# A change to a kernel

A Trainium2 kernel in raw Bass. Each change is traced through the code before it is run; then its result is given, and at the end why.

## The inputs

From the reference program:

~~~python
D_MODEL = 2048
BATCH = 1
SEQ = 256
DEPTH = 2
N_A_LAYERS = DEPTH // 2
N_B_LAYERS = DEPTH - N_A_LAYERS
RWKV_HEAD = 64
RWKV_HEADS = D_MODEL // RWKV_HEAD
D_DECAY_LORA = max(32, int(round(1.8 * D_MODEL ** 0.5 / 32)) * 32)
D_AAA_LORA = max(32, int(round(1.8 * D_MODEL ** 0.5 / 32)) * 32)
D_GATE_LORA = max(32, int(round(0.6 * D_MODEL ** 0.8 / 32)) * 32)
GN_EPS = 64e-5
MOBA_HEAD_DIM = 128
MOBA_HEADS = D_MODEL // MOBA_HEAD_DIM
MOBA_BLOCK = 256
MOBA_TOPK = 3
MOBA_Q_CHUNK = 32
NEG = -1e30
D_FF = ((8 * D_MODEL // 3 + 255) // 256) * 256
ALPHA = (2 * DEPTH) ** 0.25
BETA = (8 * DEPTH) ** -0.25
LN_EPS = 1e-5
kernel_name = "yoco_rwkv7_moba_deepnorm"
_drawn_inputs = setup_inputs
def setup_inputs(seed: int = 0) -> dict:
    key = jax.random.key(seed)
    ks = iter(jax.random.split(key, 40))
    f32 = jnp.float32
    D, F, H, N = D_MODEL, D_FF, RWKV_HEADS, RWKV_HEAD
    A, Bn = N_A_LAYERS, N_B_LAYERS
    HD = MOBA_HEADS * MOBA_HEAD_DIM
    def dense(shape, fan_in, scale=1.0):
        return jax.random.normal(next(ks), shape, f32) * (scale * fan_in ** -0.5)
    def noise(shape, s):
        return jax.random.normal(next(ks), shape, f32) * s
    ratio = jnp.arange(D, dtype=f32) / (D - 1)
    w0_base = -6.0 + 5.0 * ratio ** 0.85 + 0.5
    return {
        "x": jax.random.normal(next(ks), (BATCH, SEQ, D), f32),
        "a_mix": jax.random.uniform(next(ks), (A, 6, D), f32, 0.1, 0.9),
        "a_w_r": dense((A, D, D), D),
        "a_w_k": dense((A, D, D), D),
        "a_w_v": dense((A, D, D), D),
        "a_w_o": dense((A, D, D), D, BETA),
        "a_w0": w0_base[None, :] + noise((A, D), 0.1),
        "a_w1": dense((A, D, D_DECAY_LORA), D, 0.1),
        "a_w2": dense((A, D_DECAY_LORA, D), D_DECAY_LORA, 0.1),
        "a_a0": noise((A, D), 0.1),
        "a_a1": dense((A, D, D_AAA_LORA), D, 0.1),
        "a_a2": dense((A, D_AAA_LORA, D), D_AAA_LORA, 0.1),
        "a_g1": dense((A, D, D_GATE_LORA), D),
        "a_g2": dense((A, D_GATE_LORA, D), D_GATE_LORA),
        "a_k_k": 0.85 + noise((A, D), 0.02),
        "a_k_a": 1.0 + noise((A, D), 0.02),
        "a_r_k": -0.04 + noise((A, H, N), 0.02),
        "a_lnx_w": 1.0 + noise((A, D), 0.02),
        "a_lnx_b": noise((A, D), 0.02),
        "kv_w_k": dense((D, HD), D),
        "kv_w_v": dense((D, HD), D),
        "b_w_q": dense((Bn, D, HD), D),
        "b_w_o": dense((Bn, HD, D), HD, BETA),
        "ffn_w_gate": dense((DEPTH, D, F), D),
        "ffn_w_up": dense((DEPTH, D, F), D),
        "ffn_w_down": dense((DEPTH, F, D), F, BETA),
        "ln1_w": 1.0 + noise((DEPTH, D), 0.02),
        "ln1_b": noise((DEPTH, D), 0.02),
        "ln2_w": 1.0 + noise((DEPTH, D), 0.02),
        "ln2_b": noise((DEPTH, D), 0.02),
    }
def setup_inputs(seed=0):
    import zlib
    import numpy as np
    out = dict(_drawn_inputs(seed))
    spreads = {}
    factors = {'a_w1': 8.0,
     'a_w2': 8.0,
     'a_a0': 5.771,
     'a_a1': 8.0,
     'a_a2': 8.0,
     'a_k_k': 8.0,
     'a_k_a': 8.0,
     'a_r_k': 7.811,
     'a_lnx_w': 8.0,
     'a_lnx_b': 8.0}
    for name, (base, spread) in spreads.items():
        noise = np.random.default_rng([zlib.crc32(name.encode()), seed]).standard_normal(out[name].shape)
        drawn = base * np.exp(spread * noise) if base else spread * noise
        out[name] = __import__('jax').numpy.asarray(drawn.astype(out[name].dtype))
    for name, factor in factors.items():
        out[name] = (out[name] * factor).astype(out[name].dtype)
    return out
~~~

## The kernel

This version passes the check below. Parts that the changes do not touch are left out, as marked.

~~~python
from contextlib import ExitStack
import numpy as np
import concourse.bass as bass
from concourse import mybir
F32 = mybir.dt.float32
F32R = mybir.dt.float32r
ALU = mybir.AluOpType
ACT = mybir.ActivationFunctionType
AX = mybir.AxisListType
P = 128
D = 2048
T = 256
TT = T // P
KT = D // P
NB = 512
NJ = D // NB
# ... lines 17 to 19 left out
KC = 2
# ... lines 21 to 27 left out
LR = 96
# ... lines 29 to 46 left out
    {"inner1": 4, "outer1": 2, "inner2": 2, "state1": 2, "inner3": 2, "outer3": 2, "inner4": 2, "outer4": 2, "inner5": 2},
)
WHOLE = 4
ZOUT = [(0, ch) for ch in range(WHOLE, 7)] + [(1, ch) for ch in range(7)] + [(0, 7), (1, 7)]
ZMADE = {4: 1, 5: 2, 6: 3, 0: 4, 1: 5, 2: 6, 3: 7, 7: 8}
STEPS = 8
# ... lines 53 to 58 stand in the diff
LN_EPS = 1e-5
GN_EPS = 64e-5
NEG = -1e30
SCALE = float(P) ** -0.5
DECAY = float(np.exp(-0.5))
C_ID, C_TI, C_IND, C_I64, C_LM, C_AR, C_CAP = np.cumsum(
    [0, P, P, 2, CHUNK, LEVELS * CHUNK, 2 * CHUNK]).tolist()
C_END = C_CAP + 3 * P
def constants():
# ... lines 68 to 71 left out
    c[:, C_ID:C_ID + P] = s == t
# ... lines 73 to 98 left out
class Count:
    def __init__(self, sem):
        self.sem, self.base, self.n = sem, 0, 0
    def up(self, ins):
        ins.then_inc(self.sem, 1)
# ... lines 104 to 113 left out
def trunk(nc, x, rows, rwkv_rows, lora, w, consts, ln_rows, y):
    with ExitStack() as ctx:
        def sem(name):
            return ctx.enter_context(nc.semaphore(name))
        def sb(name, shape, dt=F32, stack=ctx):
            return stack.enter_context(nc.sbuf_tensor(name, shape, dt))
# ... lines 120 to 125 left out
        nsmall = sb("nsmall", [P, 48])
# ... lines 127 to 139 left out
        ident = sb("ident", [P, P])
        mixT = sb("mixT", [P, 6 * KT])
        lnT = sb("lnT", [P, 2 * 2 * 2 * KT])
        pad_big = sb("pad_big", [P, 32])
        with ExitStack() as early:
            big = sb("big", [P, 124 * 256], stack=early)
# ... lines 146 to 150 left out
        ps = ctx.enter_context(nc.psum_tensor("ps", [P, 8, NB], F32))
        def carve(base, at, *shape):
            n = int(np.prod(shape))
            v = base[:, at:at + n]
            if len(shape) == 1:
                return v
            names = "abcd"[:len(shape)]
            return v.rearrange(f"p ({' '.join(names)}) -> p {' '.join(names)}", **{q: n for q, n in zip(names[:-1], shape[:-1])})
        KB = 256
        K_ = carve(big, 0, TT, D)
        L_ = carve(big, 16 * KB, TT, D)
        hw = carve(big, 32 * KB, T)
        ha = carve(big, 33 * KB, T)
        hg = carve(big, 34 * KB, 2, T)
        mtmp = carve(big, 36 * KB, 2, KC, T)
        R_ = carve(big, 40 * KB, TT, D)
        KN_ = carve(big, 56 * KB, TT, D)
        A_ = carve(big, 72 * KB, TT, D)
        xT = carve(big, 88 * KB, KT, T + 1)
        V_ = carve(big, 88 * KB, TT, D)
        xxT = carve(big, 104 * KB + KB // 2, KT, T)
        LK = big[:, 16 * KB:96 * KB].rearrange("p (n x) -> p n x", n=2)
        rowsn = carve(big, 121 * KB, P)
        rowsl = carve(big, 122 * KB, P)
        xn = K_
# ... lines 176 to 181 stand in the diff
        def tmp(place, *shape):
            n = int(np.prod(shape))
            p = places[place]
            p[1] += n
            assert p[1] <= p[2], place
            return carve(p[0], p[1] - n, *shape)
        masks = carve(big, 121 * KB, C_CAP - C_TI)
# ... lines 189 to 199 left out
        S = tmp("a2t", 2, 3, CHUNK)
        PC = carve(pad_ring, 0, 3, 2, 4)
        y_sq = carve(big, 32 * KB, TT, 2 * P)
        parb, parw = carve(a2t, 28 * KB, 2, 2 * P), carve(a2t, 30 * KB, 2, 2 * P)
        g2p = [tmp("rec2", 2, 2 * P) for _ in range(3)]
        E = carve(big, 36 * KB, 2, TT, 2 * P)
        BH = (A_, K_)
        rk = carve(big, 32 * KB, NB)
        ntmp = carve(big, 36 * KB, TT, NB)
        zf = carve(big, 104 * KB + KB // 2, WHOLE * KC, T)
        rawf = raw[:].rearrange("p s k n -> p s (k n)").rearrange("p s (k n) -> p s k n", k=FK)
        H = carve(common, 0, TT, D)
        Zn = carve(common, 16 * KB, TT, D)
        hF = carve(a2t, KT * T, KT, T)
        gtmp = carve(common, 32 * KB, TT, NB)
        wb = carve(big, 40 * KB, 2, D)
        wb_last = carve(a2t, 0, 2, D)
        land = carve(big, 88 * KB, PLAIN, KC, NB)
# ... lines 218 to 220 left out
        held_hi = [spare[:, 0], spare[:, 2], done_k[0], carve(held, 32 * KB, KC, NB)]
        held_lo = [spare[:, 1], spare[:, 3], done_k[1], done[:, :, KC * NB:KC * NB + NB]]
        Kn = carve(big, 40 * KB, TT, D)
        Vn = carve(big, 56 * KB, TT, D)
        Qn = carve(big, 72 * KB, TT, D)
        okept = carve(big, 88 * KB, KEPT, 2, T)
        QKT = [carve(big, (100 + 4 * n) * KB, 2, 4 * P) for n in range(2)]
        Sm = [carve(big, (108 + 3 * n) * KB, 2, 3 * P) for n in range(2)]
        PT = [carve(big, (114 + 3 * n) * KB, 2, 3 * P) for n in range(2)]
        cap = carve(big, 120 * KB, 3 * P)
        raw_landed = [sem(f"raw_landed{s}") for s in range(RING)]
# ... lines 232 to 239 stand in the diff
            sem(n) for n in ("lmix_done", "lora1_made", "lora1_copied", "ones_set", "lora2_made", "lora2_copied"))
        mix_done, mixhi_done, act_ready = sem("mix_done"), sem("mixhi_done"), sem("act_ready")
        dve_step = sem("dve_step")
        masks_in, h0_in, wb_in, cap_in = (sem(n) for n in ("masks_in", "h0_in", "wb_in", "cap_in"))
        cum_made, cum_read, decay_done, nat_done = (sem(n) for n in ("cum_made", "cum_read", "decay_done", "nat_done"))
        ix_set, iz_made, iz_set, ixt_made, ixt_set, first_set, moved = (
            sem(n) for n in ("ix_set", "iz_made", "iz_set", "ixt_made", "ixt_set", "first_set", "moved"))
        y_centred, y_squared = sem("y_centred"), sem("y_squared")
        names = ("tr_made arT_set bkT_set g_made g_set av_made av_set uhw_made uhw_set "
                 "post_made s_made s_set y_made y_set")
        lq = [{n: sem(f"lane{s}_{n}") for n in names.split()} for s in range(2)]
        zz_done, idle_set, y_normed, pool_step = (sem(n) for n in ("zz_done", "idle_set", "y_normed", "pool_step"))
        parb_in, parw_in = ([sem(f"{n}{s}") for s in range(2)] for n in ("parb_in", "parw_in"))
        g2_in = [sem(f"g2_in{s}") for s in range(3)]
        bonus_set, last_z = sem("bonus_set"), sem("last_z")
        npar_in, rk_in, sq_asked, sq_done = (sem(n) for n in ("npar_in", "rk_in", "sq_asked", "sq_done"))
        fill_landed = [sem(f"fill_landed{s}") for s in range(RING)]
        fill_used, fill_copied = sem("fill_used"), sem("fill_copied")
        ix_turned, xt_kept = sem("ix_turned"), sem("xt_kept")
        nk_done = sem("nk_done")
        gate_made, gate_kept = sem("gate_made"), sem("gate_kept")
        z_tr, z_tr_done = sem("z_tr"), sem("z_tr_done")
        zt_kept, zhi_done, w_used = sem("zt_kept"), sem("zhi_done"), sem("w_used")
        tile_done = sem("tile_done")
        xhat_done, ln_tr, ln_aff, ln_hi, h_done = (sem(n) for n in ("xhat_done", "ln_tr", "ln_aff", "ln_hi", "h_done"))
        h_tr, hhi_done, hlo_done = (sem(n) for n in ("h_tr", "hhi_done", "hlo_done"))
        qk_tr, qkt_set, s_made, nm_set, p_set, p_normed, pt_made, pt_set, o_made, o_kept, ohi_set, olo_set, s_read = (
            sem(n) for n in ("qk_tr", "qkt_set", "s_made", "nm_set", "p_set", "p_normed", "pt_made", "pt_set", "o_made", "o_kept", "ohi_set", "olo_set", "s_read"))
        y_out = sem("y_out")
        block = ctx.enter_context(nc.Block())
        @block.sync
        def _(sp):
            def chunk(c, s, src):
                if not isinstance(c, int) or c >= RING:
                    sp.wait_ge(split_done, c - (RING - 1))
                sp.dma_start(raw[:, s], src.rearrange("(k p) n -> p k n", p=P)).then_inc(raw_landed[s], 16)
            def stream(c0, mats, kt, col):
                for n, m in enumerate(mats):
# ... lines 278 to 280 left out
            def stream_first(c0, m, done):
                for ch in range(CJ):
                    rows = m[ch * KC * P:(ch + 1) * KC * P, 0:NB]
                    if c0 + ch in LANDED:
                        s = ch % RING
                        sp.wait_ge(raw_landed[s], (c0 // RING + 1) * 16)
                        sp.wait_ge(chunk_used, done)
                        sp.dma_start(land[:, ch - RING], rows.rearrange("(k p) n -> p k n", p=P)).then_inc(raw_landed[s], 16)
                    else:
                        chunk(c0 + ch, ch % RING, rows)
            def stream_next(c0, m, cs):
                for ch in range(CJ):
                    rows = m[ch * KC * P:(ch + 1) * KC * P, cs]
                    if ch < PLAIN:
                        sp.wait_ge(chunk_used, c0 - CJ + ch + 1)
                        sp.wait_ge(raw_landed[ch], ((c0 + ch) // RING) * 16)
                        sp.dma_start(raw[:, ch], rows.rearrange("(k p) n -> p k n", p=P)).then_inc(raw_landed[ch], 16)
                    else:
                        chunk(c0 + ch, ch % RING, rows)
            def blocks(c0, mats, kt, n, n0=0):
                per = len(mats) * kt // KC
                if per % RING:
                    with sp.Fori(0, n // 2) as i:
                        for b in range(2):
                            for j in range(kt // KC):
                                c = b * (kt // KC) + j
                                chunk(i * (2 * per) + (c0 + c), c % RING,
                                      mats[0][j * KC * P:(j + 1) * KC * P, bass.ds(i * (2 * NB) + (n0 + b) * NB, NB)])
                else:
                    with sp.Fori(0, n) as i:
                        stream(i * per + c0, mats, kt, bass.ds(i * NB + n0 * NB, NB))
# ... lines 312 to 319 stand in the diff
            blocks(PH["proj"][0] + NJ * CJ, [w["r"]], KT, NJ)
            blocks(PH["proj"][0] + 2 * NJ * CJ, [w["v"]], KT, SOLID)
            def load_g2(g):
                if g >= 3:
                    sp.wait_ge(gate_made, g - 2)
                sp.dma_start(g2p[g % 3], lora["g2"][:, g * 2 * P:(g + 1) * 2 * P].rearrange("(k p) n -> p k n", p=P)).then_inc(g2_in[g % 3], 16)
            for n in range(LATE * KT // FK):
                if n == RING:
                    sp.wait_ge(chunk_used, PH["wo"][0])
# ... lines 329 to 331 left out
                cs = slice((EARLY + n // (KT // FK)) * 2 * P, (EARLY + n // (KT // FK) + 1) * 2 * P)
                if n < RING:
                    sp.wait_ge(split_done, PH["wo"][0] - RING + n + 1)
                else:
                    sp.wait_ge(fill_used, n - RING + 1)
                sp.dma_start(rawf[:, s], w["v"][ch * FK * P:(ch + 1) * FK * P, cs].rearrange("(k p) n -> p k n", p=P)).then_inc(fill_landed[s], 16)
            for g in range(3, GROUPS):
                load_g2(g)
            for g in range(WHOLE):
                sp.wait_ge(fill_used, LATE * KT // FK - RING + g + 1)
                sp.dma_start(raw[:, g], w["o"][g * KC * P:(g + 1) * KC * P, 0:NB].rearrange("(k p) n -> p k n", p=P)).then_inc(fill_landed[g], 16)
            for e, (b, ch) in enumerate(ZOUT):
                if e < RING:
                    sp.wait_ge(w_used, e + 1)
# ... lines 346 to 348 left out
            stream_next(PH["up0"][0] + CJ, w["up"][0], slice(0, NB))
# ... lines 350 to 352 left out
            stream_next(PH["kvq"][0] + CJ, w["kv_k"], slice(NB, 2 * NB))
            blocks(PH["kvq"][0] + 2 * CJ, [w["kv_k"]], KT, NJ - 2, 2)
            for n, m in enumerate(("kv_v", "q")):
                blocks(PH["kvq"][0] + (n + 1) * NJ * CJ, [w[m]], KT, NJ)
            for e, (b, ch) in enumerate(OUT):
# ... lines 358 to 360 left out
            stream_next(PH["up1"][0] + CJ, w["up"][1], slice(0, NB))
# ... lines 362 to 364 left out
            for t in range(TT):
                for b in range(NJ):
                    cs = slice(b * NB, (b + 1) * NB)
                    sp.wait_ge(h_done, 3 * TT + t * NJ + b + 1)
                    sp.dma_start(yv[:, t, cs], Zn[:, t, cs]).then_inc(y_out, 16)
            sp.wait_ge(y_out, 16 * TT * NJ)
        @block.gpsimd
        def _(pool):
            xv = x[0].rearrange("(t p) d -> p t d", p=P)
            nc.gpsimd.memset(idle[:], 0.0).then_inc(idle_set, 1)
            pool.wait_ge(idle_set, 1)
# ... lines 376 to 388 stand in the diff
                nc.gpsimd.dma_start(dst[LR:LR + 1], lora[bias]).then_inc(wa2_in, 16)
            pool.wait_ge(rows_made, 2)
            nc.gpsimd.dma_start(masks, consts[:, C_TI:C_CAP]).then_inc(masks_in, 16)
            pool.wait_ge(lora1_made, 3)
            nc.gpsimd.dma_start(R_, rwkv_rows[0:2].partition_broadcast(P)).then_inc(npar_in, 16)
            pool.wait_ge(lora2_made, 2 * NJ)
# ... lines 395 to 398 left out
            def load_row(dst, row, g, landed):
                nc.gpsimd.dma_start(dst[:, g % 2], rwkv_rows[row, g * 2 * P:(g + 1) * 2 * P].partition_broadcast(P)).then_inc(landed[g % 2], 16)
# ... lines 401 to 412 left out
            def naturals(g):
                cs = slice(g * 2 * P, (g + 1) * 2 * P)
                Pi, Pn, Pe = E[:, 0], E[:, 1], L_[:, :, cs]
# ... lines 416 to 424 left out
            def bonus(g):
                cs = slice(g * 2 * P, (g + 1) * 2 * P)
# ... lines 427 to 433 left out
            def finish(g):
                yv, vv, gv = (m[:, :, g * 2 * P:(g + 1) * 2 * P] for m in (R_, KN_, L_))
# ... lines 436 to 474 left out
            nc.gpsimd.dma_start(cap, consts[:, C_CAP:C_END]).then_inc(cap_in, 16)
# ... lines 476 to 481 left out
        def _(pe):
            mm, tr = nc.tensor.matmul, nc.tensor.transpose
            def chunk(c, ch, parity, kt, hi, lo):
                s = (ch + (CF * parity if kt == FT else 0)) % RING
                pe.wait_ge(split_done, c + (ch + 1))
                for k2 in range(KC):
                    k = ch * KC + k2
                    for t in range(TT):
                        o, tok = ps[:, 2 * parity + t, :], slice(t * P, (t + 1) * P)
                        mm(o, hi[:, k, tok], whi[:, s, k2, :], start=(k == 0), stop=False)
                        mm(o, hi[:, k, tok], wlo[:, s, k2, :], start=False, stop=False)
                        last = mm(o, lo[:, k, tok], whi[:, s, k2, :], start=False, stop=(k == kt - 1))
                last.then_inc(chunk_used, 1)
            def job(c, u, parity, kt, hi, lo):
                pe.wait_ge(bank_free[parity], u + 1)
                for ch in range(kt // KC):
                    chunk(c, ch, parity, kt, hi, lo)
            def last_job(c, u, kt, hi, lo):
                per = kt // KC
                kept = 2 * RING if c + per == CHUNKS else RING
                pe.wait_ge(bank_free[1], u + 1)
                for ch in range(per - kept):
                    chunk(c, ch, 1, kt, hi, lo)
                for t in range(TT):
                    tok = slice(t * P, (t + 1) * P)
                    for ch in range(per - kept, per):
# ... lines 508 to 511 left out
                        for k2 in range(KC):
                            k = ch * KC + k2
                            mm(ps[:, 2 + t, :], hi[:, k, tok], wh[:, k2, :], start=False, stop=False)
                            mm(ps[:, 2 + t, :], hi[:, k, tok], wl[:, k2, :], start=False, stop=False)
                            last = mm(ps[:, 2 + t, :], lo[:, k, tok], wh[:, k2, :], start=False, stop=(k == kt - 1))
# ... lines 517 to 523 left out
            def first_job(c, u, ready, ready0):
                pe.wait_ge(bank_free[0], u + 1)
                for ch in range(CJ):
                    pe.wait_ge(ready, ready0 + ch + 1)
                    chunk(c, ch, 0, KT, ahi, alo)
            def jobs(c0, j0, n, kt, hi, lo):
                per = kt // KC
# ... lines 531 to 575 stand in the diff
            def at(g, a, h):
                return (4 * g + 2 * a + h) * HD
            def columns(g, a, h):
                return slice(at(g, a, h), at(g, a, h) + HD)
            def decays(g):
                cs = slice(g * 2 * P, (g + 1) * 2 * P)
# ... lines 582 to 584 left out
                mm(ps[:, 4], tri_i, L_[:, :, cs], start=True, stop=True)
                for a in range(2):
                    for t in range(TT):
                        last = mm(ps[:, 6, 4 * a + 2 * t:4 * a + 2 * t + 2], L_[:, t, (2 * g + a) * P:(2 * g + a + 1) * P], ind, start=True, stop=True)
                last.then_inc(cum_made, 1)
            def transposes_of(g):
                for a, q in enumerate(lq):
# ... lines 592 to 595 left out
                    pairs = slice((2 * g + a) * P, (2 * g + a + 1) * P)
                    arT = A_of(a).rearrange("p (n u t c) -> p n t u c", n=2, u=2, t=TT)
                    bkT = B_of(a).rearrange("p (n t c) -> p n t c", n=2, t=TT)
                    for t in range(TT):
                        tr(arT[:, 0, t], KN_[:, t, pairs], ident[:])
                        tr(arT[:, 1, t], R_[:, t, pairs], ident[:])
                    for n in range(2):
                        for t in range(TT):
                            last = tr(bkT[:, n, t], BH[n][:, t, pairs], ident[:])
                    last.then_inc(q["tr_made"], 1)
            def products(g, a):
# ... lines 607 to 609 left out
                for x in range(2):
                    for t in range(TT):
                        for u in range(2):
                            for h in range(2):
                                last = mm(ps[half(u), 4 + 2 * a + h, (x * TT + t) * P:(x * TT + t + 1) * P], BK[half(h), a, x, t, half(u)],
# ... lines 615 to 757 left out
            def out_parts(n):
                for _ in range(n):
                    g, k2, t = part[0] // 4, part[0] // 2 % 2, part[0] % 2
# ... lines 761 to 822 left out
                    values(s + 1)
                if s + 2 < GROUPS:
                    decays(s + 2)
            for n in range(3):
                c, j = n * NJ * CJ, n * NJ
                first_job(c, j // 2, act_ready, n * (KT // KC))
# ... lines 829 to 834 stand in the diff
            for b in range(2):
                pe.wait_ge(bank_free[b], 6)
            transposes_of(0)
            fill(6)
            for a in range(2):
                products(0, a)
# ... lines 841 to 869 left out
            def z_chunk(e):
                b, ch = ZOUT[e]
                if ch == 0:
                    pe.wait_ge(bank_free[b], j // 2 + 1)
                pe.wait_ge(z_tr_done, ZMADE[ch])
                pe.wait_ge(split_done, c + e + 1)
                for k2 in range(KC):
                    k = ch * KC + k2
                    for t in range(TT):
                        o, tok, s = ps[:, 2 * b + t, :], slice(t * P, (t + 1) * P), e % RING
                        mm(o, ahi[:, k, tok], whi[:, s, k2, :], start=(b == 1 and k == 0), stop=False)
                        mm(o, ahi[:, k, tok], wlo[:, s, k2, :], start=False, stop=False)
                        last = mm(o, alo[:, k, tok], whi[:, s, k2, :], start=False, stop=(k == KT - 1))
# ... lines 883 to 888 left out
            def normed_job(n, name):
# ... lines 890 to 909 left out
                pe.wait_ge(bank_free[0], j // 2 + 1)
# ... lines 911 to 921 left out
            def ffn(layer):
                c0, j0 = PH[f"up{layer}"]
                u0 = layer * FB
                def h_transposes(i):
                    pe.wait_ge(bank_free[1], i + (j0 // 2 + 2 - u0))
# ... lines 927 to 938 left out
                pe.wait_ge(bank_free[0], j // 2 + 1)
# ... lines 940 to 952 left out
            def heads_tr(i):
                pe.wait_ge(bank_free[i // 2 % 2], (j + i // 2) // 2 + 2)
# ... lines 955 to 990 left out
            def out_chunk(e):
                b, ch = OUT[e]
                if ch == 0:
                    pe.wait_ge(bank_free[b], PH["ao"][1] // 2 + 1)
                pe.wait_ge(olo_set, ch + 1)
                pe.wait_ge(split_done, PH["ao"][0] + e + 1)
                for k2 in range(KC):
                    k = ch * KC + k2
                    for t in range(TT):
# ... lines 1000 to 1002 left out
                        last = mm(o, alo[:, k, tok], whi[:, s, k2, :], start=False, stop=(k == KT - 1))
                last.then_inc(chunk_used, 1)
            def linear(p, n):
                b, ch = p // 2 + 1, p % 2 * 4 + n
                if ch == 0:
                    pe.wait_ge(bank_free[b % 2], (j + b) // 2 + 1)
# ... lines 1009 to 1040 left out
        def _(act):
            A = nc.scalar.activation
            def split_hi(c, u, n):
                for ch in range(n):
                    s = (c + ch if isinstance(c, int) else ch) % RING
                    act.wait_ge(raw_landed[s], ((c + ch) // RING + 1 if isinstance(c, int) else u + ch // RING + 1) * 16)
                    src = raw[:, s]
                    if isinstance(c, int) and c + ch in LANDED:
                        src = land[:, LANDED[c + ch]]
                        act.wait_ge(chunk_used, c + ch - LANDED[c + ch] - RING)
# ... lines 1051 to 1063 stand in the diff
            act.wait_ge(lora1_made, 1)
            A(hw[0:LR], ps[0:LR, 4, 0:T], ACT.Tanh).then_inc(lora1_copied, 1)
# ... lines 1066 to 1082 stand in the diff
                        split_hi(i * (2 * CJ) + (c0 + b * CJ + RING), i * (2 * CJ // RING) + (c0 + b * CJ + RING) // RING, CJ)
                        act.wait_ge(chunk_used, i * (2 * CJ) + (c0 + (b + 1) * CJ))
                        nc.scalar.copy(dst[:, :, bass.ds(i * (2 * NB) + (col + b * NB), NB)], ps[:, 2 * b:2 * b + 2, :]).then_inc(bank_free[b], 1)
            def decays(g):
                act.wait_ge(cum_made, g + 1)
                act.wait_ge(nk_done, NJ)
# ... lines 1089 to 1091 left out
                A(PC[:, g % 3].rearrange("p l c -> p (l c)"), ps[:, 6, 0:8], ACT.Exp)
                A(E[:, 0], ci, ACT.Exp)
                A(E[:, 1], ci, ACT.Exp, scale=-1.0).then_inc(cum_read, 1)
            def own_decays(g):
                cs = slice(g * 2 * P, (g + 1) * 2 * P)
                A(L_[:, :, cs], L_[:, :, cs], ACT.Exp, scale=DECAY).then_inc(decay_done, 1)
            def evacuate(c0, b, dst):
                act.wait_ge(chunk_used, c0 + (b + 1) * CJ)
                nc.scalar.copy(dst[:, :, b * NB:(b + 1) * NB], ps[:, 2 * (b % 2):2 * (b % 2) + 2, :]).then_inc(bank_free[b % 2], 1)
            def square(n):
                act.wait_ge(sq_asked, n + 1)
                A(ntmp, KN_[:, :, n * NB:(n + 1) * NB], ACT.Square).then_inc(sq_done, 1)
            def project_first(n, dst, squares):
                for b in range(NJ - 1 if n < 2 else SOLID):
# ... lines 1106 to 1114 left out
                    evacuate(n * NJ * CJ, b, dst)
                if n < 2:
                    c = (n * NJ + NJ - 1) * CJ + RING
                    for g in range(CJ):
                        split_hi(c + g, (c + g) // RING, 1)
                        if g:
                            operand_hi(n + 1, g - 1)
                    operand_hi(n + 1, CJ - 1)
                    evacuate(n * NJ * CJ, NJ - 1, dst)
# ... lines 1124 to 1126 left out
            act.wait_ge(bank_free[0], 6)
            act.wait_ge(bank_free[1], 6)
            def turned(g, a):
# ... lines 1130 to 1135 left out
                nc.scalar.copy(BK[:, a], ps[:, 5 + 2 * a].rearrange("p (n t c) -> p n t c", n=2, t=TT)).then_inc(q["bkT_set"], 1)
# ... lines 1137 to 1139 left out
            def value_part(g, a):
                q = lq[a]
                act.wait_ge(q["av_made"], g + 1)
                dst = L_[:, :, (2 * g + a) * P:(2 * g + a + 1) * P].rearrange("p t (h c) -> p h t c", h=2)
                src = ps[:, 5 + 2 * a, 0:2 * P].rearrange("p (h t c) -> p h t c", h=2, t=TT)
                (nc.scalar.copy(dst, src) if a else move(dst, src)).then_inc(q["av_set"], 1)
            def outer(g, l, aside=None):
                act.wait_ge(ixt_made, 5 * g + l)
                if l < 5:
                    nc.scalar.copy(XT[g % 2][:, 0], ps[:, 0, T:2 * T]).then_inc(xt_kept, 1)
# ... lines 1150 to 1153 left out
                else:
                    nc.scalar.copy(XT[g % 2][:, 0], ps[:, 0, T:2 * T])
                    nc.scalar.copy(XT[g % 2][:, 1], ps[:, 2, 0:T]).then_inc(ixt_set, 1)
            def keep(g):
                act.wait_ge(fill_used, (g - EARLY + 1) * (KT // FK))
                nc.scalar.copy(V_[:, :, g * 2 * P:(g + 1) * 2 * P], ps[:, 3, :].rearrange("p (t c) -> p t c", t=TT)).then_inc(fill_copied, 1)
# ... lines 1160 to 1162 left out
            def squares(g):
                act.wait_ge(y_centred, g + 1)
                A(y_sq, R_[:, :, g * 2 * P:(g + 1) * 2 * P], ACT.Square).then_inc(y_squared, 1)
            def solutions(g, a):
# ... lines 1167 to 1169 left out
                (nc.scalar.copy(UHW[:, a], src) if a else move(UHW[:, a], src)).then_inc(q["uhw_set"], 1)
# ... lines 1171 to 1176 left out
            def keep_gate(g):
                act.wait_ge(gate_made, g + 1)
                nc.scalar.copy(L_[:, :, g * 2 * P:(g + 1) * 2 * P], ps[:, 3, :].rearrange("p (t c) -> p t c", t=TT)).then_inc(gate_kept, 1)
            def keep_zt(g, bank):
                act.wait_ge(z_tr, g + 1)
                nc.scalar.copy(zf[:, KC * g:KC * (g + 1)], ps[:, bank, :].rearrange("p (k t) -> p k t", k=KC)).then_inc(zt_kept, 1)
# ... lines 1183 to 1241 left out
            def z_hi(g, src):
# ... lines 1243 to 1245 left out
                nc.scalar.copy(ahi[:, k], src).then_inc(zhi_done, 1)
# ... lines 1247 to 1266 left out
            def norm_affine(n, c0):
# ... lines 1268 to 1281 left out
                nc.scalar.copy(whi[:, PLAIN], raw[:, PLAIN]).then_inc(hi_done, 1)
                affine(1)
            def held_out():
                act.wait_ge(bank_free[0], (PH["down1"][1] + NJ - 2) // 2 + 2)
                for ch in range(CHUNKS - 2 * RING, CHUNKS):
# ... lines 1287 to 1290 left out
                    nc.scalar.copy(whi[:, s] if late else held_hi[ch - CHUNKS + 2 * RING], raw[:, s]).then_inc(hi_done, 1)
            def ffn(layer):
                c0, _ = PH[f"up{layer}"]
                u0 = layer * FB
                def hidden_hi(i, f0):
                    act.wait_ge(h_tr, i + 1)
                    A(hThi[:, f0, :], ps[:, 4:6, :].rearrange("p a (k t) -> p (a k) t", k=2), ACT.Copy).then_inc(hhi_done, 1)
                split_hi(c0 + RING, c0 // RING + 1, CJ)
                act.wait_ge(chunk_used, c0 + CJ)
                A(gtmp, ps[:, 0:2, :], ACT.Silu).then_inc(bank_free[0], 1)
                split_hi(c0 + RING + CJ, c0 // RING + 1 + CJ // RING, CJ)
                act.wait_ge(h_done, (1 if layer == 0 else 3) * TT)
                with act.Fori(0, FB - 1) as i:
# ... lines 1304 to 1308 left out
                    A(gtmp, ps[:, 0:2, :], ACT.Silu).then_inc(bank_free[0], 1)
# ... lines 1310 to 1319 left out
            for b in range(2):
# ... lines 1321 to 1324 left out
                nc.scalar.copy(Kn[:, :, b * NB:(b + 1) * NB], ps[:, 2 * b:2 * b + 2, :]).then_inc(bank_free[b], 1)
# ... lines 1326 to 1328 left out
            def keep_q(b):
                act.wait_ge(chunk_used, q0 + (b + 1) * CJ)
                nc.scalar.copy(Qn[:, :, b * NB:(b + 1) * NB], ps[:, 2 * (b % 2):2 * (b % 2) + 2, :]).then_inc(bank_free[b % 2], 1)
            def probs(i):
                sm, mx = Sm[i % 2], asm[i % 2]
# ... lines 1334 to 1338 left out
            def keep_pt(i):
                act.wait_ge(pt_made, i + 1)
                nc.scalar.copy(PT[i % 2], ps[:, 4:6, 0:3 * P]).then_inc(pt_set, 1)
            def keep_out(i):
                act.wait_ge(o_made, i + 1)
                if i < KEPT:
                    nc.scalar.copy(okept[:, i], ps[:, 6:8, 0:T]).then_inc(o_kept, 1)
                    return
                act.wait_ge(chunk_used, min(PH["ao"][0], PH["ao"][0] - CJ + i + 1))
                nc.scalar.copy(ahi[:, 2 * i:2 * i + 2], ps[:, 6:8, 0:T]).then_inc(ohi_set, 1)
            def hand_over(i):
                act.wait_ge(chunk_used, PH["ao"][0] - CJ + i + 1)
                nc.scalar.copy(ahi[:, 2 * i:2 * i + 2], okept[:, i]).then_inc(ohi_set, 1)
# ... lines 1352 to 1385 left out
        def _(dve):
# ... lines 1387 to 1391 left out
            def rsqrt_seed(dst, src, t):
                I32 = mybir.dt.int32
                then(V.tensor_scalar(t.bitcast(I32), src.bitcast(I32), 1, None, ALU.logical_shift_right))
                then(V.tensor_scalar(dst.bitcast(I32), t.bitcast(I32), -1.0, float(0x5F3759DF), ALU.mult, ALU.add))
            def newton(dst, src, t):
                then(V.tensor_tensor(t, dst, dst, ALU.mult))
                then(V.scalar_tensor_tensor(out=t, in0=t, scalar=-0.5, in1=src, op0=ALU.mult, op1=ALU.mult))
                then(V.scalar_tensor_tensor(out=dst, in0=t, scalar=1.5, in1=dst, op0=ALU.add, op1=ALU.mult))
            def rsqrt(dst, src, t):
                rsqrt_seed(dst, src, t)
                for _ in range(3):
                    newton(dst, src, t)
            def split_lo(c, n, s0=0):
                for ch in range(n):
                    s = (s0 + ch) % RING
                    dve.wait_ge(hi_done, c + (ch + 1))
                    src = land[:, LANDED[c + ch]] if isinstance(c, int) and c + ch in LANDED else raw[:, s]
                    V.tensor_tensor(wlo[:, s], src, whi[:, s].bitcast(F32), ALU.subtract).then_inc(split_done, 1)
# ... lines 1410 to 1429 stand in the diff
                    dve.wait_ge(chunk_used, n * NJ * CJ - CJ + g + 1)
                if n < 2 and (g >= 2 or n):
                    dve.wait_ge(act_ready, n * (KT // KC) + g - 1)
                for k2 in range(KC):
                    k = g * KC + k2
                    ins = mixed(xxT[:, k] if n == 2 else mtmp[:, g % 2, k2], m, k)
                ins.then_inc(mix_done, 1)
            def tail(n, g):
                dve.wait_ge(mixhi_done, n * (KT // KC) + g + 1)
                V.tensor_tensor(alo[:, g * KC:(g + 1) * KC], xxT[:, g * KC:(g + 1) * KC] if n == 2 else mtmp[:, g % 2],
                                ahi[:, g * KC:(g + 1) * KC].bitcast(F32), ALU.subtract).then_inc(act_ready, 1)
            def normalise(n, part):
                cs = slice(n * NB, (n + 1) * NB)
                kn, b_, k_ = (m[:, :, cs] for m in (KN_, A_, K_))
                k_k, k_a = (bcast_row(R_[:, j, cs]) for j in range(2))
                nr = [nsmall[:, 16 * j:16 * (j + 1)] for j in range(3)]
# ... lines 1446 to 1450 left out
                if part == 0:
                    dve.wait_ge(bank_free[n % 2], 2 + n // 2)
# ... lines 1453 to 1455 left out
                elif part == 1:
# ... lines 1457 to 1463 left out
                elif part == 2:
                    then(V.scalar_tensor_tensor(out=ntmp, in0=b_, scalar=1.0, in1=k_a, op0=ALU.subtract, op1=ALU.mult))
# ... lines 1466 to 1469 left out
            def bonus(n):
                cs = slice(n * NB, (n + 1) * NB)
                dve.wait_ge(bank_free[n % 2], 4 + n // 2)
# ... lines 1473 to 1560 left out
            def group_norm(i, part):
# ... lines 1562 to 1572 left out
                elif part == 1:
                    V.tensor_tensor(heads(yv), heads(yv), per_head(gsm[:, 1]), ALU.subtract).then_inc(y_centred, 1)
# ... lines 1575 to 1639 left out
            def z_lo(g, src):
                k = slice(g * KC, (g + 1) * KC)
                dve.wait_ge(zhi_done, ZMADE[g])
                V.tensor_tensor(alo[:, k], src, ahi[:, k].bitcast(F32), ALU.subtract).then_inc(z_tr_done, 1)
# ... lines 1644 to 1671 left out
            def residual(c0, kt, n):
# ... lines 1673 to 1681 left out
                for b in range(NJ):
                    for ch in range(at, ends[b]):
# ... lines 1684 to 1687 left out
                        V.tensor_tensor(wl, raw[:, s], wh.bitcast(F32), ALU.subtract).then_inc(split_done, 1)
# ... lines 1689 to 1695 left out
                    V.scalar_tensor_tensor(out=Zn[:, :, cs], in0=H[:, :, cs], scalar=ALPHA, in1=ps[:, 2 * (b % 2):2 * (b % 2) + 2, :],
                                           op0=ALU.mult, op1=ALU.add).then_inc(bank_free[b % 2], 1)
                    dve.wait_ge(bank_free[b % 2], (c_jobs[n] + b) // 2 + 2)
                    for t in range(TT):
                        V.bn_stats(stats[:, t, b, :], Zn[:, t, cs])
            def last_block(c0, kt, n, t):
# ... lines 1702 to 1713 left out
                else:
                    ins.then_inc(bank_free[1], 1)
                    dve.wait_ge(bank_free[1], (c_jobs[n] + NJ - 1) // 2 + 2)
# ... lines 1717 to 1729 left out
            def centred(t, b):
                cs = slice(b * NB, (b + 1) * NB)
                V.tensor_scalar(Zn[:, t, cs], Zn[:, t, cs], mv[:, t, 0:1], rstd[:, t:t + 1], ALU.subtract, ALU.mult).then_inc(xhat_done, 1)
            def split_act(n, g):
# ... lines 1734 to 1736 left out
                V.tensor_tensor(alo[:, k], hF[:, k], ahi[:, k].bitcast(F32), ALU.subtract).then_inc(ln_hi, 1)
# ... lines 1738 to 1764 left out
            def ffn(layer):
                c0, j0 = PH[f"up{layer}"]
                u0 = layer * FB
                def multiply(c_end, up_seen):
                    dve.wait_ge(bank_free[0], up_seen)
                    dve.wait_ge(chunk_used, c_end)
                    V.tensor_tensor(gtmp, gtmp, ps[:, 2:4, :], ALU.mult).then_inc(bank_free[1], 1)
                def hidden_lo(i, f0):
                    dve.wait_ge(hhi_done, i + 1)
                    V.tensor_tensor(hTlo[:, f0, :], ps[:, 4:6, :].rearrange("p a (k t) -> p (a k) t", k=2),
                                    hThi[:, f0, :].bitcast(F32), ALU.subtract).then_inc(hlo_done, 1)
# ... lines 1776 to 1800 left out
            def maxima(i):
                sm, mx = Sm[i % 2], asm[i % 2][:, 0]
# ... lines 1803 to 1809 left out
                V.tensor_scalar(mx, mx, NEG / SCALE, -SCALE, ALU.max, ALU.mult).then_inc(nm_set, 1)
# ... lines 1811 to 1817 left out
            def out_lo(i):
                dve.wait_ge(ohi_set, i + 1)
                V.tensor_tensor(alo[:, 2 * i:2 * i + 2], okept[:, i] if i < KEPT else ps[:, 6:8, 0:T],
                                ahi[:, 2 * i:2 * i + 2].bitcast(F32), ALU.subtract).then_inc(olo_set, 1)
# ... lines 1822 to 1851 left out
            for t in range(TT):
                last_block(PH["down1"][0], FT, 3, t)
                for b in range(NJ):
                    cs = slice(b * NB, (b + 1) * NB)
                    V.scalar_tensor_tensor(out=Zn[:, t, cs], in0=Zn[:, t, cs], scalar=mv[:, t, 0:1], in1=wb_last[:, 0, cs],
                                           op0=ALU.subtract, op1=ALU.mult).then_inc(xhat_done, 1)
# ... lines 1858 to 1863 left out
def kernel(**inputs):
# ... lines 1865 to 1874 left out
    rows = give("mix_rows", i["a_mix"][0].reshape(6 * KT, P))
    rwkv_rows = give("rwkv_rows", np.stack([i["a_k_k"][0], i["a_k_a"][0], i["a_r_k"][0].reshape(D), i["a_lnx_w"][0], i["a_lnx_b"][0]]))
    lora = {m: give("lora_" + m, i["a_" + m][0]) for m in ("w1", "w2", "a1", "a2", "g1", "g2")}
# ... lines 1878 to 1886 left out
~~~

## The check

Each version is built for the chip and then run in the instruction-level simulator with its race detector on. The run must end, and the outputs must be finite and agree with the reference within bounds. A version can fail by a data race, a semaphore race, a deadlock, NaN or inf, wrong values, a read of memory that it has not written, or a refusal by the build. The simulator fills memory that was never written with NaN and refuses most reads of bytes that still belong to an earlier tile.

## Change 1, to the kernel above

~~~diff
--- before.py
+++ after.py
@@ -53,6 +53,8 @@
 KEPT = 4
 OUT = [(0, ch) for ch in range(6)] + [(1, ch) for ch in range(6)] + [(0, 6), (0, 7), (1, 6), (1, 7)]
 LEVELS = 6
+RING2 = KT // 2
+LORA_BANKS = (4, 2, 6)
 HEADS = 16
 DEPTH = 2
 ALPHA = float((2 * DEPTH) ** 0.25)
@@ -176,6 +178,8 @@
         w1 = carve(big, 56 * KB, KT, LR)
         a1 = carve(big, 62 * KB, KT, LR)
         g1 = carve(big, 40 * KB, KT, LG)
+        mix_w, mix_g = carve(big, 16 * KB, RING2, T), carve(big, 24 * KB, RING2, T)
+        mix_a = carve(big, 72 * KB, KT, T)
         w2 = carve(big, 0, D)
         a2 = carve(big, 8 * KB, D)
         places = {"a2t": [a2t, 0, 28 * KB], "rec2": [rec2, 0, 8192]}
@@ -232,8 +236,9 @@
         hi_done, split_done, chunk_used = sem("hi_done"), sem("split_done"), sem("chunk_used")
         bank_free = [sem("bank_free0"), sem("bank_free1")]
         x_in = [sem(f"x_in{b}") for b in range(NJ)]
-        rows_in, g1_in, wa2_in, id_in = (sem(n) for n in ("rows_in", "g1_in", "wa2_in", "id_in"))
-        wa1_in = [sem("w1_in"), sem("a1_in")]
+        rows_in, lnrows_in, wa2_in, id_in = (sem(n) for n in ("rows_in", "lnrows_in", "wa2_in", "id_in"))
+        lora1_in = [sem(f"lora1_in{q}") for q in range(NJ)]
+        lora1_step = sem("lora1_step")
         xt_made, xt_copied, xx_done, rows_made = (
             sem(n) for n in ("xt_made", "xt_copied", "xx_done", "rows_made"))
         lmix_done, lora1_made, lora1_copied, ones_set, lora2_made, lora2_copied = (
@@ -312,8 +317,10 @@
             xv = x[0].rearrange("(t p) d -> p t d", p=P)
             for b in range(NJ):
                 cs = slice(b * NB, (b + 1) * NB)
+                if b:
+                    sp.wait_ge(x_in[b - 1], 16)
                 sp.dma_start(xn[:, :, cs], xv[:, :, cs]).then_inc(x_in[b], 16)
-            sp.wait_ge(wa1_in[1], 16)
+            sp.wait_ge(lora1_in[NJ - 1], 48)
             stream(0, [w["k"]], KT, slice(0, NB))
             for b in range(1, NJ):
                 stream(b * CJ, [w["k"]], KT, slice(b * NB, (b + 1) * NB))
@@ -376,13 +383,12 @@
             def wait_aside(k, ready, value):
                 pool.wait_ge(ready, value)
                 nc.gpsimd.tensor_tensor(idle[:, k:k + 1], idle[:, 0:1], idle[:, 0:1], ALU.mult)
-            nc.gpsimd.dma_start(ident[:], consts[:, C_ID:C_ID + P]).then_inc(id_in, 16)
-            nc.gpsimd.dma_start(rowsn[0:6 * KT], rows).then_inc(rows_in, 16)
-            nc.gpsimd.dma_start(rowsl, ln_rows.rearrange("a b n (k p) -> (a b n k) p", p=P)).then_inc(rows_in, 16)
-            pool.wait_ge(x_in[1], 16)
-            nc.gpsimd.dma_start(w1, lora["w1"].rearrange("(k p) n -> p k n", p=P)).then_inc(wa1_in[0], 16)
-            nc.gpsimd.dma_start(a1, lora["a1"].rearrange("(k p) n -> p k n", p=P)).then_inc(wa1_in[1], 16)
-            nc.gpsimd.dma_start(g1, lora["g1"].rearrange("(k p) n -> p k n", p=P)).then_inc(g1_in, 16)
+            for q in range(NJ):
+                if q:
+                    pool.wait_ge(x_in[min(q, 2)], 16)
+                k = slice(q * (KT // NJ), (q + 1) * (KT // NJ))
+                for dst, m in ((w1, "w1"), (a1, "a1"), (g1, "g1")):
+                    nc.gpsimd.dma_start(dst[:, k], lora[m][q * NB:(q + 1) * NB].rearrange("(k p) n -> p k n", p=P)).then_inc(lora1_in[q], 16)
             pool.wait_ge(xt_made, KT // KC)
             for dst, m, bias in ((w2, "w2", "w0"), (a2, "a2", "a0")):
                 nc.gpsimd.dma_start(dst[0:LR], lora[m]).then_inc(wa2_in, 16)
@@ -531,45 +537,55 @@
                 with pe.Fori(0, n // 2) as i:
                     for b in range(2):
                         job(i * (2 * per) + (c0 + b * per), i + j0 // 2, b, kt, hi, lo)
-            pe.wait_ge(id_in, 16)
-            pe.wait_ge(rows_in, 32)
-            tr(ps[:, 0, 0:6 * KT], rowsn[0:6 * KT], ident[0:6 * KT, 0:6 * KT]).then_inc(rows_made, 1)
-            tr(ps[:, 2, 0:P], rowsl, ident[:]).then_inc(rows_made, 1)
-            for g in range(KT // KC):
+            def x_turned(g):
                 pe.wait_ge(x_in[g * KC * P // NB], 16)
-                if g >= 4:
-                    pe.wait_ge(xt_copied, g - 3)
+                if g >= 3:
+                    pe.wait_ge(xt_copied, g - 2)
                 for k2 in range(KC):
                     for t in range(TT):
                         k = g * KC + k2
-                        last = tr(ps[:, 4 + g % 4, k2 * T + t * P:k2 * T + (t + 1) * P], xn[:, t, k * P:(k + 1) * P], ident[:])
+                        last = tr(ps[:, g % 3, k2 * T + t * P:k2 * T + (t + 1) * P], xn[:, t, k * P:(k + 1) * P], ident[:])
                 last.then_inc(xt_made, 1)
+            def lora_step(k):
+                last = k == KT - 1
+                if k % (KT // NJ) == 0:
+                    pe.wait_ge(lora1_in[k // (KT // NJ)], 48)
+                pe.wait_ge(lmix_done, 3 * k + 1)
+                w = mm(ps[0:LR, 4, 0:T], w1[:, k, :], mix_w[:, k % RING2, :], start=(k == 0), stop=last)
+                pe.wait_ge(lmix_done, 3 * k + 2)
+                a = mm(ps[0:LR, 5, 0:T], a1[:, k, :], mix_a[:, k, :], start=(k == 0), stop=last)
+                if last:
+                    w.then_inc(lora1_made, 1)
+                    a.then_inc(lora1_made, 1)
+                pe.wait_ge(lmix_done, 3 * k + 3)
+                for m in range(2):
+                    g = mm(ps[:, 6 + m, 0:T], g1[:, k, m * P:(m + 1) * P], mix_g[:, k % RING2, :], start=(k == 0), stop=last)
+                g.then_inc(lora1_made if last else lora1_step, 1)
+            pe.wait_ge(id_in, 16)
+            x_turned(0)
+            pe.wait_ge(rows_in, 16)
+            tr(ps[:, 3, 0:6 * KT], rowsn[0:6 * KT], ident[0:6 * KT, 0:6 * KT]).then_inc(rows_made, 1)
+            x_turned(1)
+            pe.wait_ge(lnrows_in, 16)
+            tr(ps[:, 3, P:2 * P], rowsl, ident[:]).then_inc(rows_made, 1)
+            for g in range(KT // KC):
+                for k2 in range(KC):
+                    lora_step(g * KC + k2)
+                for n in range(2 * g + 2, min(2 * g + 4, KT // KC)):
+                    x_turned(n)
             pe.wait_ge(xt_copied, KT // KC)
-            for n, (m, buf) in enumerate(((w1, L_), (a1, A_))):
-                pe.wait_ge(wa1_in[n], 16)
-                mx = buf.rearrange("p t (k n) -> p (t k) n", n=T)
-                for k in range(KT):
-                    if k % KC == 0:
-                        pe.wait_ge(lmix_done, n * KT + k + KC)
-                    last = mm(ps[0:LR, 4 + n, 0:T], m[:, k, :], mx[:, k, :], start=(k == 0), stop=(k == KT - 1))
-                last.then_inc(lora1_made, 1)
-            pe.wait_ge(g1_in, 16)
-            mx = L_.rearrange("p t (k n) -> p (t k) n", n=T)
-            for k in range(KT):
-                pe.wait_ge(lmix_done, 2 * KT + k + 1)
-                for m in range(2):
-                    last = mm(ps[:, 6 + m, 0:T], g1[:, k, m * P:(m + 1) * P], mx[:, k, :], start=(k == 0), stop=(k == KT - 1))
-            last.then_inc(lora1_made, 1)
+            for b in range(2):
+                pe.wait_ge(bank_free[b], 1)
             pe.wait_ge(wa2_in, 64)
             pe.wait_ge(ones_set, 2)
             for n in range(2 * NJ):
-                if n < 2:
-                    pe.wait_ge(lora1_copied, 2 + 2 * n)
-                if n >= 2:
-                    pe.wait_ge(lora2_copied, n - 1)
+                if n % 2 == 0 and n < 4:
+                    pe.wait_ge(lora1_copied, 2 + n)
+                if n >= 3:
+                    pe.wait_ge(lora2_copied, n - 2)
                 h, m = ((hw, w2), (ha, a2))[n // NJ]
                 for t in range(TT):
-                    last = mm(ps[:, 4 + 2 * (n % 2) + t, :], h[0:LR + 1, t * P:(t + 1) * P],
+                    last = mm(ps[:, LORA_BANKS[n % 3] + t, :], h[0:LR + 1, t * P:(t + 1) * P],
                               m[0:LR + 1, (n % NJ) * NB:(n % NJ + 1) * NB], start=True, stop=True)
                 last.then_inc(lora2_made, 1)
             A_of, B_of = (lambda a: ps[:, 4 + 2 * a]), (lambda a: ps[:, 5 + 2 * a])
@@ -829,6 +845,8 @@
                 if n == 2:
                     pe.wait_ge(masks_in, 16)
                     decays(0)
+                if n == 0:
+                    pe.wait_ge(lora2_copied, 2 * NJ)
                 job(c + CJ, j // 2, 1, KT, ahi, alo)
                 if n < 2:
                     jobs(c + 2 * CJ, j + 2, NJ - 2, KT, ahi, alo)
@@ -1051,13 +1069,20 @@
                     elif not isinstance(c, int) or c + ch >= RING:
                         act.wait_ge(chunk_used, c + (ch - RING + 1))
                     nc.scalar.copy(whi[:, s], src).then_inc(hi_done, 1)
-            act.wait_ge(rows_made, 2)
-            nc.scalar.copy(mixT[:], ps[:, 0, 0:6 * KT]).then_inc(bank_free[0], 1)
-            nc.scalar.copy(lnT[:], ps[:, 2, 0:P]).then_inc(bank_free[1], 1)
+            nc.scalar.dma_start(ident[:], consts[:, C_ID:C_ID + P]).then_inc(id_in, 16)
+            nc.scalar.dma_start(rowsn[0:6 * KT], rows).then_inc(rows_in, 16)
+            nc.scalar.dma_start(rowsl, ln_rows.rearrange("a b n (k p) -> (a b n k) p", p=P)).then_inc(lnrows_in, 16)
             for g in range(KT // KC):
                 act.wait_ge(xt_made, g + 1)
-                nc.scalar.copy(xT[:, g * KC:(g + 1) * KC, 1:T + 1], ps[:, 4 + g % 4, :].rearrange("p (k t) -> p k t", k=KC)).then_inc(xt_copied, 1)
+                nc.scalar.copy(xT[:, g * KC:(g + 1) * KC, 1:T + 1], ps[:, g % 3, :].rearrange("p (k t) -> p k t", k=KC)).then_inc(xt_copied, 1)
+                if g == 0:
+                    act.wait_ge(rows_made, 1)
+                    nc.scalar.copy(mixT[:], ps[:, 3, 0:6 * KT]).then_inc(bank_free[0], 1)
+                elif g == 1:
+                    act.wait_ge(rows_made, 2)
+                    nc.scalar.copy(lnT[:], ps[:, 3, P:2 * P]).then_inc(bank_free[1], 1)
             split_hi(0, 0, RING)
+            A(nsmall[:, 0:1], ident[:, 0:1], ACT.Tanh)
             def operand_hi(n, g):
                 act.wait_ge(mix_done, n * (KT // KC) + g + 1)
                 nc.scalar.copy(ahi[:, g * KC:(g + 1) * KC], xxT[:, g * KC:(g + 1) * KC] if n == 2 else mtmp[:, g % 2]).then_inc(mixhi_done, 1)
@@ -1066,17 +1091,14 @@
             act.wait_ge(lora1_made, 2)
             nc.scalar.copy(ha[0:LR], ps[0:LR, 5, 0:T]).then_inc(lora1_copied, 1)
             A(nsmall[:, 0:1], ident[:, 0:1], ACT.Sigmoid)
-            for g in range(4):
-                operand_hi(0, g)
             act.wait_ge(lora1_made, 3)
             for m in range(2):
                 A(hg[:, m], ps[:, 6 + m, 0:T], ACT.Sigmoid).then_inc(lora1_copied, 1)
             for n in range(2 * NJ):
                 act.wait_ge(lora2_made, n + 1)
                 dst = (L_, A_)[n // NJ][:, :, (n % NJ) * NB:(n % NJ + 1) * NB]
-                A(dst, ps[:, 4 + 2 * (n % 2):6 + 2 * (n % 2), :], ACT.Sigmoid).then_inc(lora2_copied, 1)
-                if n < 4:
-                    operand_hi(0, 4 + n)
+                A(dst, ps[:, LORA_BANKS[n % 3]:LORA_BANKS[n % 3] + 2, :], ACT.Sigmoid).then_inc(lora2_copied, 1)
+                operand_hi(0, n)
             def project(c0, n, dst, col=0):
                 with act.Fori(0, n // 2) as i:
                     for b in range(2):
@@ -1410,20 +1432,21 @@
             then(V.memset(xT[:, :, 0:1], 0.0))
             V.memset(hw[LR:LR + 1], 1.0).then_inc(ones_set, 1)
             V.memset(ha[LR:LR + 1], 1.0).then_inc(ones_set, 1)
-            dve.wait_ge(bank_free[0], 1)
             def mixed(out, m, k):
                 return V.scalar_tensor_tensor(out=out, in0=xxT[:, k], scalar=mixT[:, m * KT + k:m * KT + k + 1], in1=xT[:, k, 1:T + 1],
                                               op0=ALU.mult, op1=ALU.add)
-            for n, (m, buf) in enumerate(((1, L_), (4, A_), (5, L_))):
-                mx = buf.rearrange("p t (k n) -> p (t k) n", n=T)
-                if n == 2:
-                    dve.wait_ge(lora1_made, 1)
-                for k in range(KT):
-                    if n == 0 and k % KC == 0:
-                        dve.wait_ge(xt_copied, k // KC + 1)
-                        V.tensor_tensor(xxT[:, k:k + KC], xT[:, k:k + KC, 0:T], xT[:, k:k + KC, 1:T + 1], ALU.subtract).then_inc(xx_done, 1)
-                        dve.wait_ge(xx_done, k // KC + 1)
-                    mixed(mx[:, k], m, k).then_inc(lmix_done, 1)
+            for k in range(KT):
+                if k % KC == 0:
+                    dve.wait_ge(xt_copied, k // KC + 1)
+                    V.tensor_tensor(xxT[:, k:k + KC], xT[:, k:k + KC, 0:T], xT[:, k:k + KC, 1:T + 1], ALU.subtract).then_inc(xx_done, 1)
+                    dve.wait_ge(xx_done, k // KC + 1)
+                if k == 0:
+                    dve.wait_ge(bank_free[0], 1)
+                if k >= RING2:
+                    dve.wait_ge(lora1_step, k - RING2 + 1)
+                mixed(mix_w[:, k % RING2], 1, k).then_inc(lmix_done, 1)
+                mixed(mix_a[:, k], 4, k).then_inc(lmix_done, 1)
+                mixed(mix_g[:, k % RING2], 5, k).then_inc(lmix_done, 1)
             split_lo(0, RING)
             def mix(n, m, g):
                 if n:
~~~

### Trace

1. Hunks in order.
 - Constants `RING2 = 8` and `LORA_BANKS = (4, 2, 6)`.
 - New views `mix_w`, `mix_g`, `mix_a` in `big`.
 - Semaphores: `g1_in` and `wa1_in` go; `lnrows_in`, `lora1_in[0..3]` and `lora1_step` come.
 - SP chains the x loads and waits on `lora1_in[3]`.
 - Pool loads w1/a1/g1 in quarters; ident and the row loads move to ACT.
 - PE: x transposes move to banks 0-2, both row transposes to bank 3, the lora matmuls are interleaved per k, and the second lora stage rotates over three bank pairs.
 - PE: job 1 of projection 0 gains a wait on `lora2_copied`.
 - ACT: the copies move with the banks, a Tanh warm-up is added, and `operand_hi` is moved.
 - DVE: the three mixes are made per k.

2. Do the new views overlap live bytes? `mix_w` is 8·256 words, 16-24 KB; `mix_g` is 24-32 KB; `mix_a` is 72-88 KB. Around them lie xn at 0-16, hw/ha/hg at 32-36, mtmp at 36-40, g1 at 40-56, w1 at 56-62, a1 at 62-68, xT at 88-104.5 and xxT up to 120.5. All are disjoint. ACT later writes L_ and A_ over the mixes after `lora2_made`, which PE raises behind every `lora_step`, so the reads are over.

3. Are the quarter loads counted correctly? Each `lora1_in[q]` gets three increments of 16. PE waits for 48 at k = 0, 4, 8, 12, and SP for 48 on q=3. The DMA page of the Trainium skill says only the full count means that data has landed; 48 is the full count of all three. The slice `lora[m][q * NB:(q + 1) * NB]` has 512 rows, giving k of 4, which matches `dst[:, k]`. Pool waits x_in[1], x_in[2], x_in[2], and SP issues those without needing Pool. No cycle here.

4. Does the ring of eight mixes hold? DVE at k=8 waits `lora1_step >= 1`, raised by the last g matmul of k=0, which follows the w matmul on PE. At k=15 it waits for 8, raised by k=7. Steps 0 to 14 raise it 15 times in all. PE waits `lmix_done` 1, 2, 3 at k=0 and 46, 47, 48 at k=15; DVE makes 48. These agree.

5. Does the interleave deadlock? PE runs x_turned 0 and 1, lora steps 0 and 1, x_turned 2 and 3, steps 2 and 3, x_turned 4 and 5, then steps 4 and 5, x_turned 6 and 7. x_turned(3) waits `xt_copied >= 1` for bank 0; x_turned(7) waits 5, for bank 1's last user, g=4. Steps 0 and 1 need DVE, which needs `xt_copied >= 1` and `bank_free[0] >= 1`; ACT gives both after x_turned(0) and the first row transpose. At g=1 ACT waits `rows_made >= 2`, which PE raises before the lora steps. The chain moves.

6. Do the row transposes share a bank safely? PE issues `tr(ps[:, 3, 0:6 * KT], ...)` with `rows_made` to 1, then `x_turned(1)`, `pe.wait_ge(lnrows_in, 16)`, and `tr(ps[:, 3, P:2 * P], rowsl, ident[:])`. ACT at g=0 does `act.wait_ge(rows_made, 1)` and copies `ps[:, 3, 0:6 * KT]` to mixT, raising `bank_free[0]`. So ACT reads bank 3, columns 0-95, on all partitions, while PE may write columns 128-255 of bank 3 on all partitions.

7. Does something on PE wait for that read? x_turned(1) has g=1, below 3, so it has no `xt_copied` wait; its `x_in[0]` has already been met. `lnrows_in` is a DMA completion of a load ACT issued before its copies, so it says nothing about the copy. The first PE wait that follows from the mixT copy is `lmix_done >= 1` in `lora_step(0)`, after the second transpose. PE's `bank_free` waits come much later. Nothing orders the pair.

8. Do disjoint columns make it harmless? The PSUM page says any pairing of different engines on one bank and quadrant at the same time collides, disjoint columns included, with wrong data for a reader, and that guarding must go by bank and quadrant rather than address. Before the change the two rows lay in banks 0 and 2, and ACT waited for `rows_made` 2 before either copy. Can they meet in time? ACT first copies 512 columns of bank 0, then mixT; PE meanwhile does four transposes and the lnrows wait. Overlap depends on DMA arrival, so it is possible, and the ordering is absent on every schedule.

9. The second copy, lnT, waits `rows_made >= 2`, and the next PE write of bank 3 is the second-stage n=1, behind `pe.wait_ge(bank_free[b], 1)` for both b. That side closes.

10. The second stage: n=0 uses banks 4-5 after `lora1_copied` 2; n=1 uses 2-3, free since PE's `xt_copied` 8 and `bank_free` waits; n=2 uses 6-7 after `lora1_copied` 4; n=3 uses 4-5 after `lora2_copied` 1; n=7 uses 2-3 after 5, n=4's copy. ACT reads the same pair. Banks 0-1 for first_job are free after `xt_copied` 8, and job 1 in banks 2-3 now waits `lora2_copied` 8. `decays(0)`, in banks 4 and 6, comes later still. All closed.

11. `operand_hi(0, n)` for n=0..7 still covers all eight groups. Moving it later needs nothing of DVE beyond `mix_done`. DVE's mtmp reuse waits `act_ready`. Part of that loop is left out; the printed lines show no cycle.

12. The Tanh warm-up reads ident without its own `id_in` wait, but ACT has passed `xt_made`, raised by PE after `id_in`. It writes `nsmall[:, 0:1]`, written again later by ACT's Sigmoid on the same FIFO queue. The masks load over rowsn/rowsl still waits `rows_made` 2, and w2/a2 over xn still wait `xt_made` 8.

13. Weighing: counts, ring and slots agree. The open place is bank 3, where PE's lnT transpose is not ordered with ACT's mixT read. The bytes do not overlap, so it is met as a PSUM bank conflict and not as a byte race; the one doubt is whether the check sees it when the two do not overlap in time. The forecast is a data race on bank 3 near the start.

Verdict before the run: it fails with a data race (chance of passing: 30 in 100).

### Result

The version failed with a data race.

~~~text
PsumBankConflict: PSUM bank conflict (core 0): Activation READ(ps) and the earlier PE WRITE(ps) both use PSUM bank 3, partitions 0-31, and nothing orders them: the earlier instruction is PE instruction #10 and engine Activation is only synchronized with PE instructions through #5.
Prior Instruction I-2122 :  PE Matmult wait:S[lnrows_in]>=16 out=[dt.float32@ps_set+1664:[[4096, 128], [1, 128]]] in=[dt.float32@ident_set:[[128, 128], [1, 128]], dt.float32@big_set+31232:[[31744, 128], [1, 128]]] start_tensor_calc=True stop_tensor_calc=True is_transpose=True tile_size=(128, 128) tile_position=(0, 0)  update:S[rows_made]++1
Current Instruction I-12016 : ACT TensorCopy wait:S[rows_made]>=1 out=[dt.float32@mixT_set:[[96, 128], [1, 96]]] in=[dt.float32@ps_set+1536:[[4096, 128], [1, 96]]]  update:S[bank_free0]++1
~~~

## Trying a fix

Steps 6 and 7 found it. PE #10 is the `rowsl` transpose at `ps_set+1664`; Activation, synchronized only through #5, reads `ps_set+1536` into `mixT`. A repair can hold #10 until that read ends, and `bank_free[0]` already signals exactly that.

~~~diff
--- before.py
+++ after.py
@@ -567,4 +567,5 @@
             tr(ps[:, 3, 0:6 * KT], rowsn[0:6 * KT], ident[0:6 * KT, 0:6 * KT]).then_inc(rows_made, 1)
             x_turned(1)
+            pe.wait_ge(bank_free[0], 1)
             pe.wait_ge(lnrows_in, 16)
             tr(ps[:, 3, P:2 * P], rowsl, ident[:]).then_inc(rows_made, 1)
~~~

The mixT copy raises `bank_free[0]` on completion, so the second row transpose follows the read of bank 3. No cycle arises: that copy needs only `xt_made` 1 and `rows_made` 1, both raised earlier by PE. Later increments of `bank_free[0]` come from ACT too, so the count stays ordered. What remains is a fault hidden behind this one, perhaps in the left-out mix loop or in the two unsynchronised ACT writes of `nsmall[:, 0:1]`. Chance of passing: 84 in 100.

The patched version failed with a data race.

~~~text
RaceCondition: Single-core race (core 0)
WRITE(nsmall) without proper synchronization with prior op WRITE(nsmall) which is Activation instruction #18, but this WRITE is only synchronized with Activation instructions through #13.
Prior Instruction I-12042 : ACT Activation out=[dt.float32@nsmall_set:[[48, 128], [1, 1]]] in=[dt.float32@ident_set:[[128, 128], [1, 1]], 0, 1, 0] func=ActivationFunctionType.Tanh 
Current Instruction I-12047 : ACT Activation out=[dt.float32@nsmall_set:[[48, 128], [1, 1]]] in=[dt.float32@ident_set:[[128, 128], [1, 1]], 0, 1, 0] func=ActivationFunctionType.Sigmoid 
~~~

### A second try, on top of the first

The run shows the first fault gone and another that it hid. Two ACT warm-ups write `nsmall[:, 0:1]`: the added Tanh, Activation #18, and the older Sigmoid. Counting three DMAs, eight `xT` copies and the `mixT` and `lnT` copies gives #13, the copy that raises `xt_copied` to 8. PE waits for that count, and `lora1_made` carries it back to ACT. The `split_hi` copies and the Tanh lie behind it; that they are #14 to #17 makes `RING` likely 4, its line being left out. The Tanh raises no semaphore, and nothing proves it finished before the Sigmoid, contrary to step 12's appeal to FIFO order. A repair needs a wait or separate bytes. Both results are discarded, so the Tanh can take `nsmall[:, 1:2]`; a wait would need another semaphore.

~~~diff
--- before.py
+++ after.py
@@ -1084,5 +1084,5 @@
                     nc.scalar.copy(lnT[:], ps[:, 3, P:2 * P]).then_inc(bank_free[1], 1)
             split_hi(0, 0, RING)
-            A(nsmall[:, 0:1], ident[:, 0:1], ACT.Tanh)
+            A(nsmall[:, 1:2], ident[:, 0:1], ACT.Tanh)
             def operand_hi(n, g):
                 act.wait_ge(mix_done, n * (KT // KC) + g + 1)
~~~

The two warm-ups now write different bytes, and no printed line uses column 1 before `normalise`. DVE reaches that only behind `bank_free` increments from later ACT instructions, the ordering that already covered the Sigmoid. No wait, count or allocation changes, so no deadlock is added. The risk is a left-out early use of `nsmall`, or a third fault further on in the reordered lora and mix stages. Chance of passing: 86 in 100.

The patched version passed the check.

The run confirms both repairs in the simulator; the version was not run on a chip. PE now waits before the second transpose, which gives up its overlap with the mixT copy, and separate columns cure the `nsmall` pair. The first try's "Later increments of `bank_free[0]` come from ACT too" is incomplete: DVE raises it in `residual`. The second try's "PE waits for that count, and `lora1_made` carries it back to ACT" names the wrong wait: PE's own wait for `xt_copied` 8 stands after the lora steps that raise `lora1_made`. DVE waits for 8 at k=14, and `lmix_done` carries the order to PE before `lora1_made`. "A repair needs a wait or separate bytes" misses a third way, the Tanh ahead of the `g = 7` copy. "A wait would need another semaphore" is false: ACT could wait for `lora1_copied` 2 just before the Sigmoid, since the two instructions that raise it stand behind the warm-up Tanh on ACT.

## Why change 1 failed

The Trainium skill's PSUM page guards by bank and quadrant, not by address, so disjoint columns do not excuse the missing order. The passing kernel used banks 0 and 2 and waited for `rows_made` 2 before either copy.

The second fault has a rule of its own: the check wants two writes of the same bytes ordered even when ACT issues both. Before the change the Sigmoid was the one printed ACT warm-up on that column. Its value is discarded, so no later result rests on the order of the pair.

A chip would be harmed by the bank 3 pair whenever the two overlap in time: the PSUM page measured a TensorE write against a ScalarE read as an error with wrong data. How often they overlap here is not run.

The trace in hindsight. The forecast was right, by the right cause. Steps 6 to 8 decided it. Step 2 has one false number: "xT at 88-104.5"; 16·257 = 4112 words ends at 104.0625, so the disjointness stands. On step 13's doubt, the message gives the missing order as its ground and speaks of no overlap in time; whether the two overlapped in that run is not shown. Step 11 rested partly on left-out lines. Step 12 closed the two `nsmall[:, 0:1]` writes on queue order alone, and the first try's run flagged exactly that pair; its forecast had named it as a risk but left it in. Queue order is not the order that the check asks for there, so step 12's reason is false, and step 13 was wrong to see bank 3 as the only open place.

To carry over. When a change moves two PSUM results into one bank, check that any two accesses of that bank and quadrant by different engines, reads included, are ordered in whichever direction they come, even where the columns are disjoint. When it adds a scratch write, give it bytes of its own or an order against the other reads and writes of those bytes, on the same engine too.
